# A change to a kernel

A Trainium2 kernel in Tile for eight cores. Each change is traced through the code before it is run; then its result is given, and at the end why.

## The inputs

From the reference program:

~~~python
D_MODEL = 1024
BATCH = 1
SEQ = 256
DEPTH = 1
DEC_BATCH = 1
DEC_SEQ = 512
PAST_LEN = 128
MIX_WIDTH = D_MODEL
HG_HEADS = 4
HG_KEY_DIM = 128
HG_VAL_DIM = (MIX_WIDTH // 2) // HG_HEADS
HG_FWIDTH = HG_HEADS * HG_KEY_DIM
HG_WIDTH = HG_HEADS * HG_VAL_DIM
HG_CHUNK = 64
DA_HEADS = 4
DA_QK_DIM = 64
DA_VAL_DIM = 2 * DA_QK_DIM
DA_QK_WIDTH = DA_HEADS * 2 * DA_QK_DIM
DA_WIDTH = DA_HEADS * DA_VAL_DIM
ROT_DIM = DA_QK_DIM // 4
ROPE_THETA = 500000.0
Q_BLOCK = 128
N_EXPERTS = 16
CAPACITY_FACTOR = 2
D_FF = 2816
NORM_EPS = 1e-6
IN_WIDTHS = (HG_FWIDTH, HG_FWIDTH, HG_FWIDTH, HG_WIDTH, HG_WIDTH, DA_QK_WIDTH, DA_QK_WIDTH, DA_WIDTH)
IN_WIDTH = HG_FWIDTH * 3 + HG_WIDTH * 2 + DA_QK_WIDTH * 2 + DA_WIDTH
kernel_name = "hymba_hgrn2_diffattn_ec_moe_encoder"
_drawn_inputs = setup_float32
def setup_float32(seed: int = 0) -> dict:
    key = jax.random.key(0)
    ks = jax.random.split(key, 20)
    def nrm(k, shape, scale):
        return jax.random.normal(k, shape, jnp.float32) * scale
    def gain(k, shape):
        return 1.0 + 0.02 * jax.random.normal(k, shape, jnp.float32)
    return {
        "x_prompt": nrm(ks[0], (BATCH, SEQ, D_MODEL), 1.0),
        "x_sample": nrm(ks[1], (DEC_BATCH, DEC_SEQ, D_MODEL), 1.0),
        "norm1_w": gain(ks[2], (DEPTH, D_MODEL)),
        "w_in": nrm(ks[3], (DEPTH, D_MODEL, IN_WIDTH), D_MODEL ** -0.5),
        "hg_lb_fwd": nrm(ks[4], (DEPTH + 1, HG_FWIDTH), 0.1),
        "hg_lb_bwd": nrm(ks[5], (DEPTH + 1, HG_FWIDTH), 0.1),
        "hg_norm_w": gain(ks[6], (DEPTH, HG_VAL_DIM)),
        "q_norm_w": gain(ks[7], (DEPTH, DA_QK_DIM)),
        "k_norm_w": gain(ks[8], (DEPTH, DA_QK_DIM)),
        "lambda_q1": nrm(ks[9], (DEPTH, DA_QK_DIM), 0.1),
        "lambda_k1": nrm(ks[10], (DEPTH, DA_QK_DIM), 0.1),
        "lambda_q2": nrm(ks[11], (DEPTH, DA_QK_DIM), 0.1),
        "lambda_k2": nrm(ks[12], (DEPTH, DA_QK_DIM), 0.1),
        "subln_w": gain(ks[13], (DEPTH, DA_VAL_DIM)),
        "w_out": nrm(ks[14], (DEPTH, MIX_WIDTH, D_MODEL), MIX_WIDTH ** -0.5),
        "norm2_w": gain(ks[15], (DEPTH, D_MODEL)),
        "router_w": nrm(ks[16], (DEPTH, D_MODEL, N_EXPERTS), D_MODEL ** -0.5),
        "w1": nrm(ks[17], (DEPTH, N_EXPERTS, D_MODEL, D_FF), D_MODEL ** -0.5),
        "w3": nrm(ks[18], (DEPTH, N_EXPERTS, D_MODEL, D_FF), D_MODEL ** -0.5),
        "w2": nrm(ks[19], (DEPTH, N_EXPERTS, D_FF, D_MODEL), D_FF ** -0.5),
    }
def setup_float32(seed=0):
    import zlib
    import numpy as np
    out = dict(_drawn_inputs(seed))
    spreads = {}
    factors = {'hg_lb_fwd': 8.0,
     'hg_lb_bwd': 8.0,
     'hg_norm_w': 4.407,
     'q_norm_w': 3.783,
     'k_norm_w': 4.399,
     'lambda_q1': 5.688,
     'lambda_k1': 8.0,
     'subln_w': 3.867,
     'norm2_w': 4.108,
     'lambda_q2': 7.163,
     'lambda_k2': 8.0}
    for name, (base, spread) in spreads.items():
        noise = np.random.default_rng([zlib.crc32(name.encode()), seed]).standard_normal(out[name].shape)
        drawn = base * np.exp(spread * noise) if base else spread * noise
        out[name] = __import__('jax').numpy.asarray(drawn.astype(out[name].dtype))
    for name, factor in factors.items():
        out[name] = (out[name] * factor).astype(out[name].dtype)
    return out
def setup_inputs():
    return {k: jnp.asarray(v).astype(jnp.bfloat16) for k, v in setup_float32(0).items()}
~~~

## The kernel

This version passes the check below. Parts that the changes do not touch are left out, as marked.

~~~python
import math
import numpy as np
import concourse.bass as bass
from concourse import mybir
from concourse.kernels.custom_comms.operand import get_peer_info
from concourse.libnrt import PhysicalAddress, logical_to_physical_core_id
BF = mybir.dt.bfloat16
F16 = mybir.dt.float16
F32 = mybir.dt.float32
U16 = mybir.dt.uint16
ALU = mybir.AluOpType
ACT = mybir.ActivationFunctionType
AX = mybir.AxisListType
RG = [list(range(8))]
NFLY = 3
HOLD1 = 19
HOLD2 = 29
WOUT_AT = 12
EPS = 1e-6
GRP = [(0, 256), (256, 512)]
def input_shard_spec():
    e = ("core_a", "core_b", "hbm")
    return {
        "w1": (None, e, None, None),
        "w3": (None, e, None, None),
        "w2": (None, e, None, None),
        "hg_lb_fwd": (None, e),
        "hg_lb_bwd": (None, e),
    }
def _consts():
    i = np.arange(128)
    ident = np.eye(128)
    blk = i[:, None] // 64 == i[None, :] // 64
    rot = np.zeros((128, 128))
    for o in (0, 64):
        for m in range(8):
            rot[o + m + 8, o + m] = -1.0
            rot[o + m, o + m + 8] = 1.0
    same = i[:, None] // 32 == i[None, :] // 32
    mf = same & (i[:, None] <= i[None, :])
    mb = same & (i[:, None] >= i[None, :])
    tri = i[:, None] < i[None, :]
    iota = np.tile(np.arange(64)[None, :], (128, 1))
    return np.concatenate([ident, blk, rot, mf, mb, tri, iota], 1).astype(np.int8)
def _rope():
    inv = 1.0 / (500000.0 ** (np.arange(0, 16, 2, dtype=np.float32) / np.float32(16)))
    ang = np.arange(512, dtype=np.float32)[None, :] * inv.astype(np.float32)[:, None]
    c = np.concatenate([np.cos(ang), np.cos(ang)], 0)
    s = np.concatenate([np.sin(ang), np.sin(ang)], 0)
    return np.concatenate([c, s], 1).astype(np.float32)
def kernel(tc, ins, outs):
    nc = tc.nc
    V, S, G, T, SP = nc.vector, nc.scalar, nc.gpsimd, nc.tensor, nc.sync
    SYNC = lambda: mybir.DependencyInfo(mybir.DependencyClass.Sync, mybir.DependencyReason.DATA)
    cst_d = nc.inline_tensor(_consts(), name="cst")
    rope_d = nc.inline_tensor(_rope(), name="rope")
    coef_d = nc.inline_tensor(np.array([[1, 0], [0, -1]] * 4, dtype=np.float32), name="coef")
    pid = SP.partition_id()
    x_in = [ins["x_prompt"][0], ins["x_sample"][0]]
    def xrows(t0, n):
        return x_in[0][t0:t0 + n, :] if t0 < 256 else x_in[1][t0 - 256:t0 - 256 + n, :]
    NOS = lambda: mybir.DependencyInfo(mybir.DependencyClass.NoSync, mybir.DependencyReason.DATA)
    after = lambda a, b: tc.add_manual_dep(a.ins, b.ins.name, NOS(), reason="order")
    SET6 = "natural_log_exp_and_others"
    K = 1024
    with tc.sbuf_pool(name="per", bufs=1) as per, tc.psum_pool(name="ps", bufs=8) as ps, \
            tc.sbuf_pool(name="ar", bufs=1) as ar:
        def P(shape, dt=F32):
            return ps.tile(shape, dt, tag="ps", name="ps")
        def A(name, shape, dt, kb):
            return ar.tile(shape, dt, name=name, tag=name, offset=int(kb * K))
        cst = per.tile([128, 832], F16, name="cst")
        cst8 = per.tile([128, 832], mybir.dt.int8, name="cst8")
        prm = per.tile([128, 24], BF, name="prm")
        prf = per.tile([128, 24], F32, name="prf")
        idf = per.tile([128, 128], F32, name="idf")
        idb = per.tile([128, 128], BF, name="idb")
        rwf = per.tile([128, 8, 16], F32, name="rwf")
        rw = per.tile([128, 8, 16], BF, name="rw")
        aff_all = per.tile([128, 6, 17], F32, name="aff_all")
        ident = cst[:, 0:128]
        tri16 = cst[:, 640:768]
        iota64 = cst[:, 768:832]
        ones16 = per.tile([128, 128], F16, name="ones16")
        onesn = per.tile([128, 128], BF, name="onesn")
        ls = per.tile([128, 8], F32, name="ls")
        def warm(n, prev):
            pw = P([128, 512])
            last = prev
            for _ in range(n):
                m = T.matmul(pw[:], lhsT=cst[:, 0:128], rhs=cst[:, 0:512], start=True, stop=True)
                if last is not None:
                    after(m, last)
                last = m
            return last
        ring = [4 * i for i in range(25)] + [140 + 4 * i for i in range(13)]
        NS = len(ring)
        order = list(range(WOUT_AT, WOUT_AT + 4)) + [i for i in range(NS) if not WOUT_AT <= i < WOUT_AT + 4]
        slots = ring + [ring[i] for i in order]
        wd = []
        for e in range(2):
            for c in range(11):
                for nm in ("w1", "w3"):
                    wd.append((nm, e, c, 0))
        for c in range(4):
            for e in range(2):
                for part in range(3):
                    wd.append(("w2", e, c, part))
        wd[WOUT_AT:WOUT_AT] = [("wo", q, 0, 0) for q in range(4)]
        wtiles = {}
        dmas = []
        wptr = [0]
        holds = []
        def load_w(upto):
            while wptr[0] < upto:
                k = wptr[0]
                wptr[0] += 1
                nm, e, c, part = wd[k]
                off = slots[k]
                if nm == "wo":
                    t = A(f"w{k}", [128, 2, 1024], BF, off)
                    src = ins["w_out"][0][256 * e:256 * e + 256, :].rearrange("(k p) c -> p k c", p=128)
                    dst = t[:]
                else:
                    t = A(f"w{k}", [128, 8, 256], BF, off)
                    if nm != "w2":
                        src = ins[nm][0, e][:, c * 256:(c + 1) * 256].rearrange("(kt p) c -> p kt c", p=128)
                        dst = t[:]
                    else:
                        n = 8 if part < 2 else 6
                        src = ins["w2"][0, e][part * 1024:part * 1024 + n * 128, c * 256:(c + 1) * 256].rearrange("(kt p) c -> p kt c", p=128)
                        dst = t[:, 0:n, :]
                d = SP.dma_start(out=dst, in_=src)
                for h0, trig in holds:
                    if k >= h0:
                        tc.add_manual_dep(d.ins, trig.ins.name, SYNC(), reason="after a send")
                if len(dmas) >= NFLY:
                    tc.add_manual_dep(d.ins, dmas[-NFLY].ins.name, SYNC(), reason="in flight")
                dmas.append(d)
                wtiles[wd[k]] = t
        xt = A("xt", [128, 6, 1024], BF, 104)
        win = A("win", [128, 8, 640], BF, 92)
        S.preload_act_table_set(SET6)
        sel = A("sel", [128, 672], BF, 194.5)
        pidg = G.partition_id()
        G.memset(sel[:], 0.0)
        SP.dma_start(out=xt[:, 0, :], in_=xrows(0, 128))
        SP.dma_start(out=cst8[:], in_=cst_d[:, :])
        nrm = per.tile([16, 128], BF, name="nrm")
        G.dma_start(out=nrm[0:8, :], in_=ins["norm1_w"][0].rearrange("(k p) -> k p", p=128))
        G.dma_start(out=nrm[8:16, :], in_=ins["norm2_w"][0].rearrange("(k p) -> k p", p=128))
        for j in range(1, 6):
            SP.dma_start(out=xt[:, j, :], in_=xrows(128 * j, 128))
        wsrc = ins["w_in"][0].rearrange("(kt p) c -> p kt c", p=128)
        for rr, nm in ((0, "hg_lb_fwd"), (64, "hg_lb_bwd")):
            for l in range(2):
                G.dma_start(out=prm[rr:rr + 64, 16 + l:17 + l], in_=ins[nm][l].rearrange("(p o) -> p o", o=1))
        G.dma_start(out=prm[0:64, 18:19], in_=ins["q_norm_w"][0].rearrange("(p o) -> p o", o=1))
        G.dma_start(out=prm[64:128, 18:19], in_=ins["k_norm_w"][0].rearrange("(p o) -> p o", o=1))
        blocks = [(512, 128), (1024, 192), (0, 0), (2048, 64), (2560, 256), (3072, 320)]
        for c0, w0 in blocks:
            SP.dma_start(out=win[:, :, w0:w0 + 64], in_=wsrc[:, :, bass.ds(pid * 64 + c0, 64)])
        for c0, w0 in [(1536, 384), (3584, 512)]:
            SP.dma_start(out=win[:, :, w0:w0 + 128], in_=wsrc[:, :, bass.ds((pid // 2) * 128 + c0, 128)])
        csT = A("csT", [128, 1024], F32, 184)
        cosT, sinT = csT[:, 0:512], csT[:, 512:1024]
        V.memset(cosT, 1.0)
        V.memset(sinT, 0.0)
        yo = [155.5 + 1.5 * i for i in range(8)]
        Y = {nm: A(nm, [128, 768], BF, yo[i]) for i, nm in enumerate(("K64", "Q64", "K32", "Q32", "Qd", "Kd"))}
        Sst = A("Sst", [128, 6, 128], F16, 172)
        attL = A("attL", [128, 6, 128], F16, 173.5)
        attB = A("attB", [128, 6, 128], F16, 176.5)
        qT = A("qT", [128, 768], F32, 181)
        snd = A("snd", [128, 8, 144], F16, 188)
        for nm in ("K64", "Q64", "K32", "Q32"):
            V.memset(Y[nm][:], 0.0)
        V.tensor_copy(cst[:], cst8[:])
        V.tensor_copy(idb[:], ident)
        G.tensor_copy(sel[:].rearrange("p (j w) -> p j w", w=112)[:, :, 0:16], idb[:, bass.ds(pidg * 16, 16)].unsqueeze(1).to_broadcast([128, 6, 16]))
        lamt = per.tile([64, 4], BF, name="lamt")
        for q, nm in enumerate(("lambda_q1", "lambda_k1", "lambda_q2", "lambda_k2")):
            G.dma_start(out=lamt[:, q:q + 1], in_=ins[nm][0].rearrange("(p o) -> p o", o=1))
        coef = per.tile([128, 2], F32, name="coef")
        G.dma_start(out=coef[:], in_=coef_d[bass.ds(pidg, 1), :].to_broadcast([128, 2]))
        for o in (0, 64):
            G.dma_start(out=csT[o:o + 16, :], in_=rope_d[:, :])
        G.dma_start(out=prm[:, 19:20], in_=ins["hg_norm_w"][0].rearrange("(p o) -> p o", o=1))
        G.dma_start(out=prm[:, 20:21], in_=ins["subln_w"][0].rearrange("(p o) -> p o", o=1))
        G.dma_start(out=rw[:], in_=ins["router_w"][0].rearrange("(p k) e -> p k e", k=8))
        G.dma_start(out=prm[:, 8:16], in_=ins["norm2_w"][0].rearrange("(p k) -> p k", k=8))
        xo = A("xo", [96, 1024], BF, 102)
        load_w(HOLD1)
        EE = mybir.EngineType
        ss = per.tile([128, 12], F32, name="ss")
        rstd = ss[:, 6:12]
        jka = A("jka", [128, 1024], BF, 128)
        jkv = A("jkv", [128, 1024], BF, 130)
        xs = A("xs", [128, 6, 1024], F16, 116)
        xT = A("xT", [128, 8, 768], F16, 80)
        f_, b_ = slice(0, 64), slice(64, 128)
        lb = per.tile([128, 8], F32, name="lb")
        qs = 128.0 ** -0.5
        lpr = per.tile([64, 2], F32, name="lpr")
        sgn = per.tile([128, 2], F32, name="sgn")
        qw = per.tile([128, 1], F32, name="qw")
        bqk = per.tile([128, 3, 6], F32, name="bqk")
        dec = per.tile([128, 6], F32, name="dec")
        dg = A("dg", [128, 6, 128], F16, 141)
        vv = A("vv", [128, 6, 256], F16, 167.5)
        mx = per.tile([128, 6], F32, name="mx")
        den = per.tile([128, 6], F32, name="den")
        c128 = lambda ap: ap.rearrange("c (b m) -> c b m", m=128)
        def to_send(dst_, c0, n):
            j0, j1 = c0 // 128, (c0 + n) // 128
            dst = dst_[:, :, 16 * j0:16 * j1]
            return dst.rearrange("c s (j p) -> c j s p", p=16)
        def tokv(ap):
            return ap.rearrange("c (j s p) -> c j s p", s=8, p=16)
        def proj(w0):
            res = [P([128, n]) for c0, n in GRP]
            for kt in range(8):
                for (c0, n), pp in zip(GRP, res):
                    T.matmul(pp[:], lhsT=win[:, kt, w0:w0 + 128], rhs=xT[:, kt, c0:c0 + n], start=kt == 0, stop=kt == 7)
            return res
        def proj1(w0, g):
            c0, n = GRP[g]
            pp = P([128, n])
            for kt in range(8):
                T.matmul(pp[:], lhsT=win[:, kt, w0:w0 + 128], rhs=xT[:, kt, c0:c0 + n], start=kt == 0, stop=kt == 7)
            return pp
        def values(j):
            pp = P([128, 2, 256])
            for i in range(2):
                for kt in range(8):
                    T.matmul(pp[:, i, :], lhsT=xT[:, kt, 128 * (j + i):128 * (j + i) + 128], rhs=win[:, kt, 384:640], start=kt == 0, stop=kt == 7)
            return pp
        with tc.manual_schedule(engines={EE.DVE, EE.Activation, EE.PE, EE.Pool}):
            V.memset(ls[:, 6:7], EPS)
            V.memset(ls[:, 7:8], 1.0)
            V.memset(sgn[0:64, 0:1], 1.0)
            V.memset(sgn[64:128, 0:1], -1.0)
# ... lines 243 to 250 left out
            def own_rows(js):
                for j in js:
                    for c in range(2):
                        T.matmul(pxo[c][:], lhsT=sel[:, 96 * j:96 * j + 96], rhs=xt[:, j, 512 * c:512 * c + 512], start=j == 0, stop=j == 5)
            own_rows(range(4))
            def sq(j):
                if j % 2 == 0:
                    S.activation(jka[:], xt[:, j, :], ACT.Square, accum_out=ss[:, j:j + 1])
                else:
                    V.scalar_tensor_tensor(jkv[:], xt[:, j, :], 1.0, xt[:, j, :], ALU.mult, ALU.mult, accum_out=ss[:, j:j + 1])
            def rs_(j):
                S.activation(rstd[:, j:j + 2], ss[:, j:j + 2], ACT.Ln, scale=1.0 / 1024.0, bias=ls[:, 6:7])
                S.activation(rstd[:, j:j + 2], rstd[:, j:j + 2], ACT.Exp, scale=-0.5)
            def xs_(j):
                for q in (j, j + 1):
                    V.tensor_scalar(xs[:, q, :], xt[:, q, :], rstd[:, q:q + 1], None, ALU.mult)
# ... lines 267 to 279 left out
            for jp, kts in ((0, range(6)), (2, range(6)), (4, range(6)), (0, (6, 7)), (2, (6, 7)), (4, (6, 7))):
                if jp == 2 and len(kts) == 6:
                    own_rows((4, 5))
                    for c in range(2):
                        S.activation(xo[:, 512 * c:512 * c + 512], pxo[c][:], ACT.Copy)
                for kt in kts:
                    for j in (jp, jp + 1):
                        T.transpose(pts[kt][:, 128 * j:128 * j + 128], xs[:, j, 128 * kt:128 * kt + 128], ident)
            for kt in range(8):
                if kt in (1, 4, 6):
                    S.activation(xT[:, kt, :], pts[kt][:], ACT.Copy, scale=prf[:, kt:kt + 1])
                else:
                    V.tensor_scalar(xT[:, kt, :], pts[kt][:], prf[:, kt:kt + 1], None, ALU.mult)
            V.tensor_copy(prf[:, 16:19], prm[:, 16:19])
            V.tensor_sub(lb[:, 0:1], prf[:, 17:18], prf[:, 16:17])
# ... lines 295 to 307 left out
            KK = A("KK", [128, 768], BF, 134.5)
            QQ = A("QQ", [128, 768], BF, 136)
# ... lines 310 to 332 left out
            S.activation(G2[:], Tf[:], ACT.Ln, scale=lb[:, 3:4], bias=lb[:, 4:5])
            pa.append(proj1(256, 1))
            sa = A("sa", [128, 768], BF, 122)
            ac = A("ac", [128, 768], F16, 116)
# ... lines 337 to 353 left out
            Z = Z2[:, 1:769]
# ... lines 355 to 359 left out
            for c0, n in GRP:
                pn.append(P([128, n]))
                T.matmul(pn[-1][:], lhsT=blkb[:], rhs=sa[:, c0:c0 + n], start=True, stop=True)
            pq.append(proj1(0, 1))
            for (c0, n), pp in zip(GRP, pn):
                S.activation(rq[:, c0:c0 + n], pp[:], ACT.Ln, bias=ls[:, 6:7])
# ... lines 366 to 379 left out
            def dlev(L, D, eng):
                nb = 768 // (2 * L)
                v3 = lambda t: t[:].rearrange("c (b h l) -> c b h l", h=2, l=L)
                R = Z.rearrange("c (b m) -> c b m", m=2 * L)[:, :, L:L + 1].to_broadcast([128, nb, L])
                Z3 = Z.rearrange("c (b h l) -> c b h l", h=2, l=L)
                eng.tensor_tensor(v3(D)[:, :, 0, :], R, Z3[:, :, 0, :], ALU.subtract)
                eng.tensor_tensor(v3(D)[:, :, 1, :], Z3[:, :, 1, :], R, ALU.subtract)
            def ymul(L, Wt, Y_, src, hf, eng=V):
                v3 = lambda t: t[:].rearrange("c (b h l) -> c b h l", h=2, l=L)
                eng.tensor_tensor(v3(Y_)[f_, :, hf, :], v3(src)[f_, :, hf, :], v3(Wt)[f_, :, hf, :], ALU.mult)
                eng.tensor_tensor(v3(Y_)[b_, :, 1 - hf, :], v3(src)[b_, :, 1 - hf, :], v3(Wt)[b_, :, 1 - hf, :], ALU.mult)
            D32 = A("D32", [128, 768], F32, 140.5)
            G.tensor_tensor(Dd[:].rearrange("c (b m) -> c b m", m=32), Z.rearrange("c (b m) -> c b m", m=32), r32, ALU.subtract)
# ... lines 393 to 405 left out
            for c0, n in GRP:
                pr.append(P([128, n]))
                T.matmul(pr[-1][:], lhsT=rotf[:], rhs=qn[:, c0:c0 + n], start=True, stop=True)
            for c0, n in GRP:
                G.tensor_tensor(qc[:, c0:c0 + n], qn[:, c0:c0 + n], cosT[:, 0:n], ALU.mult)
            G.tensor_tensor(c128(D2[:]), c128(Z), bqk[:, 1, :].unsqueeze(2).to_broadcast([128, 6, 128]), ALU.subtract)
            dlev(32, D32, V)
            V.tensor_scalar(Dd[:], Dd[:], 85.0, -85.0, ALU.min, ALU.max)
            S.activation(Wb_[2][:], D32[:], ACT.Exp)
            S.activation(vv[:, 0:2, :], pv0[:], ACT.Copy)
# ... lines 416 to 444 left out
            ymul(32, Wb_[2], Y["K32"], KK, 0, G)
            for i, rr in enumerate((f_, b_)):
                G.tensor_copy(snd[rr, :, 96:144].rearrange("c s (j p) -> c j s p", p=16), tokv(qs_[b_, 384 * i:384 * i + 384]))
            def pview(g):
                c0, n = GRP[g]
                po_ = 0 if c0 else 4096
                return pall[:, po_:po_ + n // 128 * n].rearrange("p (i n) -> p i n", n=n)
            def score_mm(j):
                c0, n = GRP[j > 1]
                pp = P([128, n])
                T.matmul(pp[:], lhsT=qT[:, 128 * j:128 * j + 128], rhs=kT[:, c0:c0 + n], start=True, stop=True)
                return pp
            def score_max(j, pp):
                V.tensor_reduce(mx[:, j:j + 1], pp[:], AX.X, ALU.max, negate=True)
                S.activation(pview(int(j > 1))[:, j - (2 if j > 1 else 0), :], pp[:], ACT.Exp, bias=mx[:, j:j + 1], accum_out=den[:, j:j + 1])
            def score_scale(j, eng=V):
                V.reciprocal(den[:, j:j + 1], den[:, j:j + 1])
                eng.tensor_scalar(dg[:, j, :], ident, den[:, j:j + 1], ls[:, 4:5], ALU.mult, ALU.mult)
            def att_tr(g, kt, eng):
                c0, n = GRP[g]
                nt = n // 128
                pr16 = pview(g)
                pt = P([128, n], F32)
                for i in range(nt):
                    T.matmul(pt[:, 128 * i:128 * i + 128], lhsT=pr16[:, i, 128 * kt:128 * kt + 128], rhs=dg[:, c0 // 128 + i, :], start=True, stop=True)
                if eng is S:
                    S.activation(pTs[g][:, kt, :], pt[:], ACT.Copy)
                else:
                    V.tensor_copy(pTs[g][:, kt, :], pt[:])
            pTs = [pall[:, 4096 + 512:4096 + 1024].rearrange("p (i n) -> p i n", n=256), pall[:, 2048:4096].rearrange("p (i n) -> p i n", n=512)]
            def att_out(g):
                c0, n = GRP[g]
                nt = n // 128
                po = P([128, n])
                for kt in range(nt):
                    m = T.matmul(po[:], lhsT=vv[:, c0 // 128 + kt, 128:256], rhs=pTs[g][:, kt, :], start=kt == 0, stop=kt == nt - 1)
                return m, S.activation(to_send(sdd, c0, n), tokv(po[:]), ACT.Copy)
            def gla_att(g):
# ... lines 483 to 498 left out
            def gla_out(g):
                c0, ncol = GRP[g]
                nn, n0 = ncol // 128, c0 // 128
                po = P([128, ncol])
                for i in range(nn):
                    n = n0 + i
                    cs = slice(128 * n, 128 * n + 128)
                    o_ = po[:, 128 * i:128 * i + 128]
                    T.matmul(o_, lhsT=Sst[:, n, :], rhs=QI[:, cs], start=True, stop=False)
                    T.matmul(o_, lhsT=vv[:, n, 0:128], rhs=attB[:, n, :], start=False, stop=False)
                    m = T.matmul(o_, lhsT=vv[:, n, 0:128], rhs=attL[:, n, :], start=False, stop=True)
                return S.activation(to_send(snd, c0, ncol), tokv(po[:]), ACT.Copy)
            p0, p1, p2, p3 = score_mm(0), score_mm(1), score_mm(2), score_mm(3)
            score_max(0, p0)
            score_max(1, p1)
            S.activation(Wb_[5][:], D1[:], ACT.Exp, scale=sgn[:, 0:1])
            G.tensor_tensor(QI[:], QQ[:], Wb_[5][:], ALU.mult)
# ... lines 516 to 526 left out
            U = {}
            for grp in ((2, 3, 4, 5), (0, 1)):
                pu = P([128, len(grp), 128])
                for i, n in enumerate(grp):
                    T.matmul(pu[:, i, :], lhsT=kd[:, n, :], rhs=vv[:, n, 0:128], start=True, stop=True)
                    U[n] = pu[:, i, :]
# ... lines 533 to 558 left out
            m_last, e_last = att_out(1)
            holds.append((wptr[0], e_last))
            V.tensor_copy(prf[:, 19:21], prm[:, 19:21])
            V.tensor_tensor(rwf[:], rw[:], prm[:, 8:16].unsqueeze(2).to_broadcast([128, 8, 16]), ALU.mult)
# ... lines 563 to 575 left out
        on = A("on", [128, 4, 96], F32, 125)
# ... lines 577 to 582 left out
        sw8 = per.tile([128, 2], F32, name="sw8")
        V.tensor_scalar(sw8[:, 0:1], prf[:, 20:21], 0.8, None, ALU.mult)
        V.tensor_copy(sw8[:, 1:2], prf[:, 19:20])
        sh = per.tile([96, 4], F32, name="sh")
        po2_ = [P([96, 512]), P([96, 512])]
        def outproj(half, prev):
            for c in range(2):
                for kt in range(4 * half, 4 * half + 4):
                    m = T.matmul(po2_[c][:], lhsT=cat[:, kt, :], rhs=wtiles[("wo", kt // 2, 0, 0)][:, kt % 2, 512 * c:512 * c + 512], start=kt == 0, stop=kt == 7)
                    if prev is not None:
                        after(m, prev)
        wl = warm(7, m_last)
        for k in range(2):
            src = (r5[:, :, 0, 0:96], r5[:, :, 1, 0:96]) if k == 0 else (rd[:, :, 0, :], rd[:, :, 1, :])
            V.tensor_tensor(oc[:, k], src[0], src[1], ALU.add)
            S.activation(o2[:, k], oc[:, k], ACT.Square)
            pp = P([128, 384])
            m = T.matmul(pp[:], lhsT=onesn[:], rhs=o2[:, k].rearrange("c h t -> c (h t)"), start=True, stop=True)
            after(m, wl)
            rk = ro[:, k].rearrange("c h t -> c (h t)")
            S.activation(rk, pp[:], ACT.Ln, bias=ls[:, 6:7] if k == 0 else ls[:, 5:6])
            S.activation(rk, rk, ACT.Exp, scale=-0.5)
            if k == 0:
                for d, rd_ in enumerate((f_, b_)):
                    for i, rs_ in enumerate((f_, b_)):
                        G.tensor_copy(gt[rd_, :, 48 * i:48 * i + 48], r5[rs_, :, d, 96:144])
                V.scalar_tensor_tensor(on[:], oc[:, 0], sw8[:, 1:2], ro[:, 0], ALU.mult, ALU.mult)
                V.tensor_tensor(cat[:, 0:4, :], on[:], gt[:], ALU.mult)
            else:
                V.scalar_tensor_tensor(cat[:, 4:8, :], oc[:, 1], sw8[:, 0:1], ro[:, 1], ALU.mult, ALU.mult)
        wl = warm(8, m)
# ... lines 614 to 618 left out
        af = per.tile([96, 17], F32, name="af")
# ... lines 620 to 623 left out
        for q in range(2):
# ... lines 625 to 627 left out
            if q == 0:
                S.activation(hT[:, 0:4, :], pt[:], ACT.Copy)
            else:
                V.tensor_copy(hT[:, 4:8, :], pt[:])
        pl = P([96, 16])
        for kt in range(8):
            m = T.matmul(pl[:], lhsT=hT[:, kt, :], rhs=rwf[:, kt, :], start=kt == 0, stop=kt == 7)
        wl = warm(13, m)
        lg = per.tile([96, 16], F32, name="lg")
# ... lines 637 to 642 left out
        idx = per.tile([128, 2], F32, name="idx")
        idxa = per.tile([128, 8, 2], F32, name="idxa")
# ... lines 645 to 647 left out
        i1 = cc.remote_dma_broadcast_einops(aff_all[:], af[:], remote_sem=s1_, repeat="R (j p) f -> S (R p) j f", sizes=dict(j=6, p=16))
        holds.append((HOLD2, cc.last_trigger))
        load_w(NS)
        i2 = cc.remote_dma_broadcast_einops(h_all[:], hs[:], remote_sem=s2_, repeat="R (j p) f -> S (R p) j f", sizes=dict(j=6, p=16))
        cc.wait_inc(s1_, i1, acquire=[aff_all[:]])
        cc.wait_inc(s2_, i2, acquire=[h_all[:]])
        xeT = A("xeT", [128, 8, 2, 96], BF, 116)
        hid = A("hid", [128, 2, 22, 96], BF, 119)
        Gu = A("Gu", [128, 6, 128], F16, 131.5)
        cj = [A(f"cj{i}", [128, 512], BF, 136 + i) for i in range(4)]
        ao = per.tile([128, 6, 2], F32, name="ao")
        V.tensor_copy(ao[:], aff_all[:, :, bass.ds(V.partition_id() * 2, 2)])
        nao = per.tile([128, 6, 2], F32, name="nao")
        V.tensor_scalar(nao[:], ao[:], -1.0, None, ALU.mult)
        cnt = per.tile([128, 6, 2], F32, name="cnt")
        for c0, n in GRP[::-1]:
            j0, nt = c0 // 128, n // 128
            for e in range(2):
# ... lines 666 to 669 left out
                for i in range(nt):
                    j = j0 + i
                    if e == 0:
                        V.tensor_scalar(cj[i % 2][:, 0:n], pp[:], ao[:, j, e:e + 1], 0.0, ALU.is_gt, ALU.add, accum_out=cnt[:, j, e:e + 1])
                    else:
                        sg_ = S.activation(cj[2 + i % 2][:, 0:n], pp[:], ACT.Sign, bias=nao[:, j, e:e + 1], accum_out=cnt[:, j, e:e + 1])
        mk = per.tile([128, 6, 2], F16, name="mk")
        for c0, n in GRP:
            j0, j1, cap = c0 // 128, (c0 + n) // 128, n // 8
            V.tensor_scalar(mk[:, j0:j1, 0], cnt[:, j0:j1, 0], cap - 0.5, None, ALU.is_lt)
            V.tensor_scalar(mk[:, j0:j1, 1], cnt[:, j0:j1, 1], 2.0 * cap - n, None, ALU.is_lt)
        presilu = S.preload_act_table_set("silu_and_others")
        after(presilu, sg_)
        wl = warm(7, m)
        psl = P([128, 6, 2])
        m = T.matmul(psl[:], lhsT=tri16, rhs=mk[:], start=True, stop=False, skip_group_check=True)
        after(m, wl)
        for jj, j1 in ((0, 2), (2, 6), (3, 6), (4, 6)):
            m = T.matmul(psl[:, jj + 1:j1, :], lhsT=ones16[:], rhs=mk[:, jj:jj + 1, :].to_broadcast([128, j1 - jj - 1, 2]), start=False, stop=jj == 4, skip_group_check=True)
        wl = warm(5, m)
        sl = per.tile([128, 6, 2], F32, name="sl")
        sl16 = per.tile([128, 6, 2], F16, name="sl16")
        V.scalar_tensor_tensor(sl[:], mk[:], -1000.0, psl[:], ALU.mult, ALU.add)
        V.tensor_scalar(sl16[:], sl[:], 1000.0, None, ALU.add)
        for j0, j1, w in ((2, 6, 64), (0, 2, 32)):
            gu = Gu[:, j0:j1, 0:2 * w].rearrange("p j (e w) -> p j e w", e=2)
            io = iota64[:, 0:w].unsqueeze(1).to_broadcast([128, 2, w])
            for j in range(j0, j1):
                V.tensor_tensor(gu[:, j - j0], io, sl16[:, j, :].unsqueeze(2).to_broadcast([128, 2, w]), ALU.is_equal)
        for dt in range(8):
            pp = P([128, 2, 96])
            for j in range(2, 6):
                m = T.matmul(pp[:, :, 0:64], lhsT=h_all[:, j, 128 * dt:128 * dt + 128], rhs=Gu[:, j, :].rearrange("p (e w) -> p e w", e=2), start=j == 2, stop=j == 5)
                after(m, wl)
            for j in range(2):
                T.matmul(pp[:, :, 64:96], lhsT=h_all[:, j, 128 * dt:128 * dt + 128], rhs=Gu[:, j, 0:64].rearrange("p (e w) -> p e w", e=2), start=j == 0, stop=j == 1)
            if dt % 2:
                after(S.activation(xeT[:, dt], pp[:], ACT.Copy, scale=prf[:, 8 + dt:9 + dt]), presilu)
            else:
                V.tensor_scalar(xeT[:, dt], pp[:], prf[:, 8 + dt:9 + dt], None, ALU.mult)
        tg = per.tile([128, 6, 3], F16, name="tg")
        toki = per.tile([128, 6], mybir.dt.int32, name="toki")
        G.iota(toki[:, 0:2], pattern=[[128, 2]], base=0, channel_multiplier=1)
        G.iota(toki[:, 2:6], pattern=[[128, 4]], base=0, channel_multiplier=1)
        G.tensor_copy(tg[:, :, 0:1], toki[:].unsqueeze(2))
        G.tensor_copy(tg[:, :, 1:3], ao[:])
        gp = per.tile([128, 2], F32, name="gp")
        gq = per.tile([96, 2], F32, name="gq")
        G.memset(idx[:], 0.0)
        def slot_info():
            pi = P([128, 2, 3])
            for j in range(2, 6):
                T.matmul(pi[:, 0, :], lhsT=Gu[:, j, :], rhs=tg[:, j, :], start=j == 2, stop=j == 5)
            for j in range(2):
                T.matmul(pi[0:64, 1, :], lhsT=Gu[:, j, 0:64], rhs=tg[:, j, :], start=j == 0, stop=j == 1)
            V.tensor_copy(idx[:, 0:1], pi[:, 0, 0:1])
            V.tensor_copy(idx[0:64, 1:2], pi[0:64, 1, 0:1])
            for e in range(2):
                V.tensor_copy(gp[64 * e:64 * e + 64, 0:1], pi[64 * e:64 * e + 64, 0, 1 + e:2 + e])
                V.tensor_copy(gp[32 * e:32 * e + 32, 1:2], pi[32 * e:32 * e + 32, 1, 1 + e:2 + e])
                V.tensor_copy(gq[0:64, e:e + 1], pi[64 * e:64 * e + 64, 0, 1 + e:2 + e])
                V.tensor_copy(gq[64:96, e:e + 1], pi[32 * e:32 * e + 32, 1, 1 + e:2 + e])
            i3 = cc.remote_dma_broadcast_einops(idxa[:], idx[:], remote_sem=s3_, repeat="R p e -> S p R e")
            cc.wait_inc(s3_, i3, acquire=[idxa[:]])
            cch.__exit__(None, None, None)
            io512 = A("io512", [128, 512], F16, 139)
            ioi = A("ioi", [128, 512], mybir.dt.int32, 133)
            G.iota(ioi[:], pattern=[[1, 512]], base=0, channel_multiplier=0)
            G.tensor_copy(io512[:], ioi[:])
            return io512
        fg = [(0, 4), (4, 4), (8, 4), (12, 4), (16, 4), (20, 2)]
        wpos = {d_: i for i, d_ in enumerate(wd)}
        for e in range(2):
            for f0, nf in fg:
                p1, p3 = P([128, nf, 96]), P([128, nf, 96])
                for i in range(nf):
                    f = f0 + i
                    for pq, nm in ((p1, "w1"), (p3, "w3")):
                        w = wtiles[(nm, e, f // 2, 0)]
                        for dt in range(8):
                            T.matmul(pq[:, i, :], lhsT=w[:, dt, 128 * (f % 2):128 * (f % 2) + 128], rhs=xeT[:, dt, e, :], start=dt == 0, stop=dt == 7)
                s1 = ar.tile([128, nf, 96], F32, name="s1", tag=f"s1{e}{f0}", offset=int((133 + 1.5 * (f0 // 4 % 2)) * K))
                S.activation(s1[:], p1[:], ACT.Silu)
                V.tensor_tensor(hid[:, e, f0:f0 + nf, :], s1[:], p3[:], ALU.mult)
                done = wpos[("w3", e, (f0 + nf - 1) // 2, 0)] + 1
                nfree = 4
                while nfree < len(order) and order[nfree] < done:
                    nfree += 1
                load_w(min(len(wd), NS + nfree))
                if e == 0 and f0 == 4:
                    io512 = slot_info()
        ohS = A("ohS", [128, 8, 512], F16, 184)
        ohP = A("ohP", [64, 8, 256], F16, 192.5)
        for r in range(8):
            V.tensor_scalar(ohS[:, r, :], io512[:], idxa[:, r, 0:1], None, ALU.is_equal)
            V.tensor_scalar(ohP[:, r, :], io512[0:64, 0:256], idxa[0:64, r, 1:2], None, ALU.is_equal)
        pidv = V.partition_id()
        fin = [A(f"fin{c}", [128, 6, 8, 32], BF, o) for c, o in enumerate((176, 179, 130, 136))]
        yas = [A(f"yas{c}", [128, 8, 32], F16, 100 + 0.5 * c) for c in range(4)]
        yap = [A(f"yap{c}", [64, 8, 32], F16, 102 + 0.5 * c) for c in range(4)]
        id16 = cst[:, 0:128]
        hres = A("hres", [128, 6, 4, 32], F16, 133)
        rinv = per.tile([128, 6], F32, name="rinv")
        V.reciprocal(rinv[:], aff_all[:, :, 16])
        for j in range(6):
            V.tensor_scalar(hres[:, j], h_all[:, j, :].rearrange("p (c r f) -> p c r f", c=4, r=8)[:, :, bass.ds(pidv, 1), :].rearrange("p c o f -> p c (o f)"), rinv[:, j:j + 1], None, ALU.mult)
        with tc.collective(replica_groups=RG, shared_outs=[t[:] for t in yas + yap + fin], sems=12) as cc:
            def down(c, e, yT):
                pp = [P([128, 96]), P([128, 96])]
                for p0, p1 in ((0, 8), (8, 16), (16, 22)):
                    for b in range(2):
                        for f in range(p0, p1):
                            w = wtiles[("w2", e, c, f // 8)]
                            T.matmul(pp[b][:], lhsT=w[:, f % 8, 128 * b:128 * b + 128], rhs=hid[:, e, f, :], start=f == 0, stop=f == 21)
                for b in range(2):
                    V.tensor_copy(yT[:, b, 64 * e:64 * e + 64], pp[b][:, 0:64])
                    S.activation(yT[:, b, 128 + 32 * e:160 + 32 * e], pp[b][:, 64:96], ACT.Copy)
            def down_rows(c, e, ys, yp):
                pp = [P([96, 128]), P([96, 128])]
                for p0, p1 in ((0, 8), (8, 16), (16, 22)):
                    for b in range(2):
                        for f in range(p0, p1):
                            w = wtiles[("w2", e, c, f // 8)]
                            T.matmul(pp[b][:], lhsT=hid[:, e, f, :], rhs=w[:, f % 8, 128 * b:128 * b + 128], start=f == 0, stop=f == 21)
                for b in range(2):
                    V.tensor_scalar(ys[64 * e:64 * e + 64, 4 * b:4 * b + 4].rearrange("p s f -> p (s f)"), pp[b][0:64, :], gq[0:64, e:e + 1], None, ALU.mult)
                    S.activation(yp[32 * e:32 * e + 32, 4 * b:4 * b + 4].rearrange("p s f -> p (s f)"), pp[b][64:96, :], ACT.Copy, scale=gq[64:96, e:e + 1])
            def y_tiles(c):
                return per.tile([128, 8, 32], F16, name=f"ys{c % 2}"), per.tile([64, 8, 32], F16, name=f"yp{c % 2}")
            def rows(yT, ys, yp):
                pt, pq = P([128, 256], F16), P([64, 256], F16)
                for b in range(2):
                    T.transpose(pt[:, 128 * b:128 * b + 128], yT[:, b, 0:128], id16)
                    T.transpose(pq[:, 128 * b:128 * b + 128], yT[:, b, 128:192], id16)
                V.tensor_scalar(ys[:].rearrange("p s f -> p (s f)"), pt[:], gp[:, 0:1], None, ALU.mult)
                S.activation(yp[:].rearrange("p s f -> p (s f)"), pq[:], ACT.Copy, scale=gp[0:64, 1:2])
            def send(c, ys, yp, sem, sem_p):
                inc = cc.remote_dma_broadcast_einops(yas[c][:], ys[:], remote_sem=sem, rearrange="R p S f -> S p R f")
                inp = cc.remote_dma_broadcast_einops(yap[c][:], yp[:], remote_sem=sem_p, rearrange="R p S f -> S p R f")
                if sem is sem_p:
                    cc.wait_inc(sem, inc + inp, acquire=[yas[c][:], yap[c][:]])
                else:
                    cc.wait_inc(sem, inc, acquire=[yas[c][:]])
                    cc.wait_inc(sem_p, inp, acquire=[yap[c][:]])
            def combine_p(c):
                pP = P([128, 2, 32])
                for j in range(2):
                    for r in range(8):
                        T.matmul(pP[:, j, :], lhsT=ohP[:, r, 128 * j:128 * j + 128], rhs=yap[c][:, r, :], start=r == 0, stop=r == 7)
                V.tensor_tensor(fin[c][:, 0:2, 0, :], pP[:], hres[:, 0:2, c, :], ALU.add)
            def combine_s(c, half=None):
                j0, j1 = (0, 4) if half is None else (2 * half, 2 * half + 2)
                pS = P([128, 4, 32])
                for j in range(j0, j1):
                    for r in range(8):
                        T.matmul(pS[:, j, :], lhsT=ohS[:, r, 128 * j:128 * j + 128], rhs=yas[c][:, r, :], start=r == 0, stop=r == 7)
                V.tensor_tensor(fin[c][:, 2 + j0:2 + j1, 0, :], pS[:, j0:j1], hres[:, 2 + j0:2 + j1, c, :], ALU.add)
            def gather(parts, first=None):
                for arm in tc.SwitchCoreId([EE.Pool, EE.SP], n=256):
                    rank = arm.logical % 8
                    at = lambda r: PhysicalAddress.from_phys(logical_to_physical_core_id(arm.logical - rank + r, arm.node_id_4), node_id=arm.node_id_4)
                    if first is not None:
                        first()
                    if rank == 0:
                        inc = sum(bin(get_peer_info(at(r), arm.pa).peer_dma_mask).count("1") for r in range(1, 8))
                        for c, j0, j1, sem in parts:
                            cc.wait_inc(sem, inc, acquire=[fin[c][:, j0:j1, 1:8, :]])
                        for c, j0, j1, _ in parts:
                            fv = fin[c][:].rearrange("p j r f -> p j (r f)")
                            for a, b, o in ((max(j0, 0), min(j1, 2), 0), (max(j0, 2), min(j1, 6), 1)):
                                if a < b:
                                    dst = outs[o][0].rearrange("(j p) d -> p j d", p=128)[:, a - 2 * o:b - 2 * o, 256 * c:256 * c + 256]
                                    SP.dma_start(out=dst, in_=fv[:, a:b, :])
                    else:
                        to = get_peer_info(arm.pa, at(0))
                        for c, j0, j1, sem in parts:
                            pieces = [([fin[c][:, j, 0, :]], [bass.Dst(fin[c][:, j, rank, :], rid=to.peer_routing_id, pnc=to.peer_pid, write_sem=sem.sem)]) for j in range(j0, j1)]
                            cc.remote_dma_fused([bass.RemoteDMATransfer(dma_engine_mask=to.peer_dma_mask, pieces=pieces)])
            for c in range(4):
                ys, yp = y_tiles(c)
                if c < 3:
                    yT = A(f"yT{c}", [128, 2, 192], F16, 116 + 0.75 * (c % 2))
                    down(c, 0, yT)
                else:
                    down_rows(c, 0, ys, yp)
                if c in (1, 2):
                    combine_p(c - 1)
                    combine_s(c - 1)
                if c < 3:
                    down(c, 1, yT)
                    rows(yT, ys, yp)
                if c < 2:
                    send(c, ys, yp, cc.sems[c], cc.sems[c])
                elif c == 2:
                    gather([(q, 0, 6, cc.sems[5 + q]) for q in (0, 1)])
                    send(c, ys, yp, cc.sems[c], cc.sems[c])
                else:
                    down_rows(c, 1, ys, yp)
                    combine_p(2)
                    gather([(2, 0, 2, cc.sems[7])], lambda: send(3, ys, yp, cc.sems[3], cc.sems[4]))
            combine_s(2)
            combine_s(3, 0)
            combine_s(3, 1)
            combine_p(3)
            gather([(2, 2, 6, cc.sems[8]), (3, 2, 4, cc.sems[9]), (3, 4, 6, cc.sems[10]), (3, 0, 2, cc.sems[11])])
~~~

## The check

Each version is built for the chip and then run in the instruction-level simulator with its race detector on. The run must end, and the outputs must be finite and agree with the reference within bounds. A version can fail by a data race, a semaphore race, a deadlock, NaN or inf, wrong values, a read of memory that it has not written, or a refusal by the build. The simulator fills memory that was never written with NaN and refuses most reads of bytes that still belong to an earlier tile. Tile gives a tile its slot at its first write; tiles of one tag take their slots in the order in which the code first writes them, while other ready work may be reordered; a deadlock over slots is found when the kernel is built. The race detector takes semaphore waits and drains, with what follows from them, as order. Queue order serves between TensorE's matmuls and transposes, except in the row-tile case below; on another engine it does not order a compute instruction's write after an earlier compute instruction's read, whatever the distance. It also counts as data races, when nothing orders them, two engines on one PSUM bank and 32-partition quadrant, reads included; two matmuls from different row tiles of one tiling mode into one bank and quadrant; and two Pool instructions in which different Q7 cores both read or both write the same 16 partitions, the cores being counted from each operand's start partition. A wait on an engine's compute instruction covers its earlier compute instructions. Most reads of SBUF or PSUM bytes last written under another tensor's name are refused, padding included.

## Change 1, to the kernel above

~~~diff
--- before.py
+++ after.py
@@ -16,6 +16,7 @@
 HOLD1 = 19
 HOLD2 = 29
 WOUT_AT = 12
+W2PART = [(0, 8), (8, 8), (16, 6), (19, 3)]
 EPS = 1e-6
 GRP = [(0, 256), (256, 512)]
 def input_shard_spec():
@@ -106,6 +107,7 @@
             for e in range(2):
                 for part in range(3):
                     wd.append(("w2", e, c, part))
+        wd.append(("w2", 1, 3, 3))
         wd[WOUT_AT:WOUT_AT] = [("wo", q, 0, 0) for q in range(4)]
         wtiles = {}
         dmas = []
@@ -127,8 +129,9 @@
                         src = ins[nm][0, e][:, c * 256:(c + 1) * 256].rearrange("(kt p) c -> p kt c", p=128)
                         dst = t[:]
                     else:
-                        n = 8 if part < 2 else 6
-                        src = ins["w2"][0, e][part * 1024:part * 1024 + n * 128, c * 256:(c + 1) * 256].rearrange("(kt p) c -> p kt c", p=128)
+                        f0, n = W2PART[part]
+                        n = 3 if (e, c, part) == (1, 3, 2) else n
+                        src = ins["w2"][0, e][f0 * 128:(f0 + n) * 128, c * 256:(c + 1) * 256].rearrange("(kt p) c -> p kt c", p=128)
                         dst = t[:, 0:n, :]
                 d = SP.dma_start(out=dst, in_=src)
                 for h0, trig in holds:
@@ -786,11 +789,12 @@
                     S.activation(yT[:, b, 128 + 32 * e:160 + 32 * e], pp[b][:, 64:96], ACT.Copy)
             def down_rows(c, e, ys, yp):
                 pp = [P([96, 128]), P([96, 128])]
-                for p0, p1 in ((0, 8), (8, 16), (16, 22)):
+                for part, (p0, p1) in enumerate(((0, 8), (8, 16), (16, 19), (19, 22))):
+                    part = part if e else min(part, 2)
                     for b in range(2):
                         for f in range(p0, p1):
-                            w = wtiles[("w2", e, c, f // 8)]
-                            T.matmul(pp[b][:], lhsT=hid[:, e, f, :], rhs=w[:, f % 8, 128 * b:128 * b + 128], start=f == 0, stop=f == 21)
+                            w = wtiles[("w2", e, c, part)]
+                            T.matmul(pp[b][:], lhsT=hid[:, e, f, :], rhs=w[:, f - W2PART[part][0], 128 * b:128 * b + 128], start=f == 0, stop=f == 21)
                 for b in range(2):
                     V.tensor_scalar(ys[64 * e:64 * e + 64, 4 * b:4 * b + 4].rearrange("p s f -> p (s f)"), pp[b][0:64, :], gq[0:64, e:e + 1], None, ALU.mult)
                     S.activation(yp[32 * e:32 * e + 32, 4 * b:4 * b + 4].rearrange("p s f -> p (s f)"), pp[b][64:96, :], ACT.Copy, scale=gq[64:96, e:e + 1])
~~~

### Trace

**1. Hunks, in order.**
- `W2PART` adds a table of (first f-tile, count): (0,8), (8,8), (16,6), (19,3).
- `wd.append(("w2", 1, 3, 3))` adds one entry at the end of the weight list, hence one more tile, tag and ring slot.
- In `load_w`, the w2 source rows come from `W2PART`. For (e, c, part) = (1, 3, 2) the count becomes 3.
- `down_rows` runs four f ranges and takes its tile by part, with row index `f - W2PART[part][0]`.

**2. Does the new split load and read the right rows?** Parts 0 and 1 give rows 0..1023 and 1024..2047, as before. Part 2 gives 2048 plus 768 rows, or 384 rows for (1,3). Part 3 gives 19*128 = 2432 plus 384 = 2816, which is D_FF.

In `down_rows(3, 1)`, f=0 reads part 0 index 0, f=15 reads part 1 index 7, f=16..18 read part 2 indices 0..2, and f=19..21 read part 3 indices 0..2. All are written by their DMAs. For e=0, `min(part, 2)` keeps f=16..21 on part 2, indices 0..5, with n = 6.

`down` still uses `f // 8`, but only for c < 3, where part 2 is whole. The matmul operands keep shapes [128, 96] and [128, 128], and `start`/`stop` still fall on f=0 and f=21 of each bank. Values and coverage close here.

**3. Is there a ring entry for the added tile?** The list held 44 + 24 + 4 = 72 entries and now holds 73, so the new index is k = 72. `wd[WOUT_AT:WOUT_AT]` inserts the four wo entries after the append, so the new entry stays last. `ring` has 25 + 13 = 38 offsets and `slots` has 76, so `slots[72]` exists. No index error.

**4. Which bytes does k = 72 use?** `slots[72]` is `ring[order[34]]`. `order` begins 12, 13, 14, 15, then 0..11, then 16 onward. Thus order[4] = 0, order[15] = 11, order[16] = 16 and order[34] = 34.

`ring[34]` is 140 + 4*9 = 176. The tile `w72` is [128, 8, 256] BF, 4096 bytes a partition, so it occupies 176 to 180 KiB; the tile has all eight rows although the DMA fills three. The former last entry, k = 71, uses ring[33] = 172, ending exactly at 176.

**5. When is it loaded?** Slot 34 first held k = 34. Minus the four wo entries that is weight 30, i.e. w1 of e=1, c=4. For e=1 and f0=8 the group covers c=4 and 5. `wpos[("w3",1,5,0)]` is 4 + 22 + 11 = 37, so `done` = 38 and `nfree` reaches 38. `load_w(min(73, 76))` then issues k = 72. For f0=4 (c=2, 3), `done` is 34, so order[34] = 34 is not yet free. Reuse of the earlier weight is therefore placed after its matmuls in the code. The load is written before the last FFN groups and before anything of the down phase.

**6. Who else lives at 176..180 after that?** The line `for c, o in enumerate((176, 179, 130, 136))` places `fin0` at 176 and `fin1` at 179. Each is 6*8*32*2 = 3072 bytes, so fin0 covers 176..179 and fin1 covers 179..182. Both overlap `w72`: fin0 wholly, fin1 in its first KiB. `ohS` at 184 and `ohP` at 192.5 do not overlap. Older users such as `attB` at 176.5 belong to the first phase, before weight 34 in that slot.

**7. Can w72 be given up before fin0 and fin1 are taken?** Its only reader is `down_rows(3, 1)`, in the branch `else: down_rows(c, 1, ys, yp)` at c == 3. The writes of fin0 come far earlier: `combine_p(c - 1)` runs at c == 1 and writes `fin[0][:, 0:2, 0, :]`. `w72` is first written first, so `fin0` must wait for its release, and that release needs the matmuls over f=19..21 of `down_rows(3, 1)`. Code order alone is not yet a cycle, since other ready work may be reordered.

**8. Could PE run `down_rows(3, 1)` early and break the wait?** The collective opens with `shared_outs=[t[:] for t in yas + yap + fin]`. Peers write these tiles, so the core must have fin0 and fin1 in hand before it tells its peers that the outputs are ready. On that reading, remote traffic of this collective waits for the release of w72.

`send(0, ...)` is such traffic, and `cc.wait_inc(..., acquire=[yas[c][:], yap[c][:]])` guards yas[0] and yap[0]. The first write of `pP` in `combine_p(0)` is a matmul on `yap[c][:, r, :]`, so it stands behind that wait.

`pP` has tag "ps", as do the two banks `pp` of `down_rows(3, 1)`. Tiles of one tag are first written in code order, so those banks cannot be taken until `pP` of `combine_p(0)` has been written. The loop is: w72 release, down_rows(3,1) matmuls, pP of combine_p(0), yas/yap arrival, readiness of fin0, w72 release.

**9. What if readiness did not cover fin?** fin0 would then be claimed by its vector write. `pP` and `pS` for c=0 and c=1 would hold four of eight banks until the release, and the other four could carry `down` and `down_rows`. A schedule might exist locally, but peers write `fin[c][:, j, rank, :]` on rank 0 remotely, into bytes that w72 still holds unless readiness orders them. That path ends in a race, so it does not make the overlap safe. The opening handshake's internals are not printed, which leaves some doubt over the mode.

**10. Remaining places.** The extra SP DMA keeps its `NFLY` dependency on the third previous one and the `holds` dependencies. The four-range loop in `down_rows` only changes the interleaving of two banks; both are written by TensorE under one tile position, with f ascending in each. The lines left out of `gla_att` do not bear on this.

**11. Weighing.** The value mapping is sound. The certain fault is space: the 73rd tile lands on 176..180 KiB, which fin0 and fin1 need from the start of the down phase, while its reader is near the end of it. The expected first failure is a cycle over slots, found when the kernel is built. A race on fin is the less likely alternative.

Verdict before the run: it deadlocks (chance of passing: 4 in 100).

### Result

The version deadlocked.

~~~text
concourse.bass_interp.DeadlockException: Deadlock detected!
Tile fin0_1975 (needed by I-1996, InstRemoteDMABroadcastHostgenTriggerAnt from kernel.py::779) is waiting for a slot of tag 'fin0' (without tag= or offset=, a tile's tag is its name) of pool 'ar' (bufs=1); live tiles on the bytes of that tag's free slots: w72_1778.
Tile fin1_1976 (needed by I-1996, InstRemoteDMABroadcastHostgenTriggerAnt from kernel.py::779) is waiting for a slot of tag 'fin1' (without tag= or offset=, a tile's tag is its name) of pool 'ar' (bufs=1); live tiles on the bytes of that tag's free slots: w72_1778.
If tiles on the same bytes must be live at the same time, give one of them other bytes, for example with offset= or a larger ring window.
Core 0, ins I-2109, InstRemoteDMABroadcastHostgenTriggerAnt from kernel.py::811 deadlocked waiting for instruction I-1996, InstRemoteDMABroadcastHostgenTriggerAnt from kernel.py::779 to complete in instruction I-2109
Core 0, ins I-2110, InstRemoteDMABroadcastHostgenTriggerAnt from kernel.py::812 deadlocked waiting for instruction I-1996, InstRemoteDMABroadcastHostgenTriggerAnt from kernel.py::779 to complete in instruction I-2110
Core 0, ins I-2110, InstRemoteDMABroadcastHostgenTriggerAnt from kernel.py::812 deadlocked waiting for instruction I-2109, InstRemoteDMABroadcastHostgenTriggerAnt from kernel.py::811 to start in instruction I-2110
Core 0, ins I-2111, InstRemoteWaitInc from kernel.py::814 deadlocked waiting for instruction I-2110, InstRemoteDMABroadcastHostgenTriggerAnt from kernel.py::812 to complete in instruction I-2111
Core 0, ins I-2111, InstRemoteWaitInc from kernel.py::814 deadlocked waiting for instruction I-2109, InstRemoteDMABroadcastHostgenTriggerAnt from kernel.py::811 to complete in instruction I-2111
Core 0, ins I-2111, InstRemoteWaitInc from kernel.py::814 deadlocked waiting for instruction I-1996, InstRemoteDMABroadcastHostgenTriggerAnt from kernel.py::779 to start in instruction I-2111
[cut]
~~~

## Trying a fix

Steps 6 to 8 found this fault: w72_1778 holds 176..180 KiB, so fin0_1975 (176..179) and fin1_1976 (179..182) have no slot at I-1996, on which sends I-2109 and I-2110 wait. Its three filled rows need only 1.5 KiB, free above fin1 at 182.

~~~diff
--- before.py
+++ after.py
@@ -98,5 +98,5 @@
         NS = len(ring)
         order = list(range(WOUT_AT, WOUT_AT + 4)) + [i for i in range(NS) if not WOUT_AT <= i < WOUT_AT + 4]
-        slots = ring + [ring[i] for i in order]
+        slots = ring + [ring[i] for i in order[:34]] + [182]
         wd = []
         for e in range(2):
@@ -125,5 +125,5 @@
                     dst = t[:]
                 else:
-                    t = A(f"w{k}", [128, 8, 256], BF, off)
+                    t = A(f"w{k}", [128, 3 if part == 3 else 8, 256], BF, off)
                     if nm != "w2":
                         src = ins[nm][0, e][:, c * 256:(c + 1) * 256].rearrange("(kt p) c -> p kt c", p=128)
~~~

slots[72] becomes 182, and three rows of 512 bytes end at 183.5 KiB, between fin1 and ohS at 184. The earlier holder is w35 at 180..184, the w3 weight of e=1, c=4, whose matmuls precede the load after f0=8. Reads use indices 0..2 only. The remaining risk is a left-out tile on these bytes, or a second fault behind the deadlock; both look unlikely. Chance of passing: 92 in 100.

The patched version passed the check.

The run confirms that 182 to 183.5 KiB was free for `w72`; it does not test either hunk alone, and the patched version was not run on a chip. The patch cures the fault for the check and keeps the change whole. It gives up spare places: `slots` now ends at index 72. The `nfree` test still reads place 34, though the bytes were place 35's; the matmuls of that group are the last readers of both.

## Why change 1 failed

Of tiles placed by offset that overlap, Tile keeps the first writes in program order, and each waits for the last use of the tiles written earlier on its bytes. The message names `w72` as the live tile and the opening trigger as what needs both fin tiles; the last use of `w72`, in `down_rows(3, 1)`, stands behind that trigger, as step 8 derives from the code. Before the change the list ended at k = 71, whose tile stops exactly at 176 KiB. That end of the list, and no check in `load_w`, kept the reused places of the ring clear of `fin0` and `fin1`.

On a chip. The build stops while the instructions are being ordered, so no program exists and nothing reaches a chip.

The trace in hindsight. The forecast was right. Steps 4, 6 and 7 decided it: the new entry's place in the ring, the tiles fixed on it, and the late reader. Step 8 took `shared_outs` to tie those tiles to the start of remote traffic; the message bears this out. Its further link through the "ps" banks is not shown in the printed part of the message. The result settles the doubt of step 9: readiness does cover the fin tiles. Step 5 holds as well, and the patched version relies on it: the load still comes after e=1, f0=8.

To carry over. When a change adds an entry to a list of tiles placed by a ring of offsets, compute the new entry's bytes and check which tiles fixed on those bytes must be held, for instance as a collective's shared outputs, before the new tile's last reader can run.
